# A change to a kernel

A Trainium2 kernel in raw Bass for eight cores. Each change is traced through the code before it is run; then its result is given, and at the end why.

## The inputs

From the reference program:

~~~python
D_MODEL = 2048
BATCH = 4
SEQ = 2048
DEPTH = 1
DEC_BATCH = 32
DEC_SEQ = 16
PAST_LEN = 4096
CHUNK = 64
Q_BLOCK = 128
EPS = 1e-6
MLA_HEADS = 8
Q_LORA = 512
KV_LORA = 512
NOPE_DIM = 128
ROPE_DIM = 64
V_DIM = 128
ROPE_THETA = 10000.0
MLA_SCALE = (NOPE_DIM + ROPE_DIM) ** -0.5
GLA_HEADS = 4
GLA_DK = 128
GLA_DV = 256
GATE_RANK = 16
GATE_TAU = 16.0
MLA_WIDTH = MLA_HEADS * V_DIM
GLA_WIDTH = GLA_HEADS * GLA_DV
MIX_WIDTH = MLA_WIDTH + GLA_WIDTH
IN_SPLITS = (Q_LORA, KV_LORA, ROPE_DIM, GLA_HEADS * GLA_DK, GLA_HEADS * GLA_DK, GLA_WIDTH, GATE_RANK, GLA_WIDTH)
D_IN = Q_LORA + KV_LORA + ROPE_DIM + 2 * GLA_HEADS * GLA_DK + GLA_WIDTH + GATE_RANK + GLA_WIDTH
D_FF = -(-8 * D_MODEL // (3 * 256)) * 256
PLE_DIM = 256
def setup_inputs(seed: int = 0) -> dict:
    key = jax.random.key(seed)
    ks = jax.random.split(key, 32)
    def nrm(k, shape, scale):
        return jax.random.normal(k, shape, jnp.float32) * scale
    def gain(k, n):
        return 1.0 + 0.05 * jax.random.normal(k, (DEPTH, n), jnp.float32)
    return {
        "x_prompt": nrm(ks[0], (BATCH, SEQ, D_MODEL), 1.0),
        "x_sample": nrm(ks[1], (DEC_BATCH, DEC_SEQ, D_MODEL), 1.0),
        "cache_ckv": nrm(ks[2], (DEPTH, DEC_BATCH, PAST_LEN, KV_LORA), 1.0),
        "cache_krope": nrm(ks[3], (DEPTH, DEC_BATCH, PAST_LEN, ROPE_DIM), 1.0),
        "state_gla": nrm(ks[4], (DEPTH, DEC_BATCH, GLA_HEADS, GLA_DK, GLA_DV), 2.0),
        "p_prompt": nrm(ks[5], (DEPTH, BATCH, SEQ, PLE_DIM), 1.0),
        "p_sample": nrm(ks[6], (DEPTH, DEC_BATCH, DEC_SEQ, PLE_DIM), 1.0),
        "g_pre_mix": gain(ks[7], D_MODEL),
        "w_in": nrm(ks[8], (DEPTH, D_MODEL, D_IN), D_MODEL ** -0.5),
        "g_q": gain(ks[9], Q_LORA),
        "w_uq": nrm(ks[10], (DEPTH, Q_LORA, MLA_HEADS * (NOPE_DIM + ROPE_DIM)), Q_LORA ** -0.5),
        "w_uk": nrm(ks[11], (DEPTH, KV_LORA, MLA_HEADS, NOPE_DIM), KV_LORA ** -0.5),
        "g_kv": gain(ks[12], KV_LORA),
        "w_ga": nrm(ks[13], (DEPTH, GATE_RANK, GLA_HEADS * GLA_DK), GATE_RANK ** -0.5),
        "b_ga": nrm(ks[14], (DEPTH, GLA_HEADS * GLA_DK), 0.1),
        "w_uv": nrm(ks[15], (DEPTH, KV_LORA, MLA_HEADS, V_DIM), KV_LORA ** -0.5),
        "g_gla": gain(ks[16], GLA_DV),
        "w_out": nrm(ks[17], (DEPTH, MIX_WIDTH, D_MODEL), MIX_WIDTH ** -0.5),
        "g_post_mix": gain(ks[18], D_MODEL),
        "g_pre_ffn": gain(ks[19], D_MODEL),
        "w_gate": nrm(ks[20], (DEPTH, D_MODEL, D_FF), D_MODEL ** -0.5),
        "w_up": nrm(ks[21], (DEPTH, D_MODEL, D_FF), D_MODEL ** -0.5),
        "w_down": nrm(ks[22], (DEPTH, D_FF, D_MODEL), D_FF ** -0.5),
        "g_post_ffn": gain(ks[23], D_MODEL),
        "w_ple": nrm(ks[24], (DEPTH, PLE_DIM, D_MODEL), PLE_DIM ** -0.5),
        "w_ple_gate": nrm(ks[25], (DEPTH, D_MODEL, D_MODEL), D_MODEL ** -0.5),
    }
~~~

## The kernel

This version passes the check below. Parts that the changes do not touch are left out, as marked.

~~~python
import numpy as np
import concourse.bass as bass
import concourse.mybir as mybir
from concourse.bass_utils import run_bass_kernel_spmd
from contextlib import ExitStack
F32 = mybir.dt.float32
BF16 = mybir.dt.bfloat16
AF = mybir.ActivationFunctionType
ALU = mybir.AluOpType
D = 2048
NOWN = 1088
NNAT = 2112
# ... lines 13 to 92 left out
def build_program(cf_off, cf_n, cb_off, cb_n):
# ... lines 94 to 98 left out
    x_t = din("x_t", [16, 128, 2048])
    xs_t = din("xs_t", [128, 1024])
    x_ownT = din("x_ownT", [D, NOWN])
    p_ownT = din("p_ownT", [256, NOWN])
    c_tok = din("c_tok", [32, 128, 2048])
    c_ft = din("c_ft", [32, 128, 2048])
    c_rt = din("c_rt", [32, 64, 512])
    st_in = din("st_in", [4, 4, 128, 256])
    constf = din("constf", [128, cf_n])
    constb = din("constb", [128, cb_n])
    ropek = din("ropek", [128, 17 * 128])
    ropeq = din("ropeq", [128, NOWN])
    gvec = din("gvec", [128, 74])
    w_c_t = din("w_c_t", [4, 128, 2048])
    w_kg_t = din("w_kg_t", [128, 1280])
    w_k_t = din("w_k_t", [128, 8192])
    w_v_t = din("w_v_t", [2, 128, 8192])
    w_q_t = din("w_q_t", [128, 8192])
    w_cq_t = din("w_cq_t", [4, 128, 2048])
    w_r_t = din("w_r_t", [8, 128, 2048])
    w_uq_t = din("w_uq_t", [128, 8192])
    w_uk = din("w_uk", [512, 1024])
    w_ukT = din("w_ukT", [128, 4096])
    w_uv = din("w_uv", [512, 1024])
    w_ga = din("w_ga", [17, 512])
    w_out_t = din("w_out_t", [16, 128, 2048])
    w_gu_t = din("w_gu_t", [88, 128, 2048])
    w_down_t = din("w_down_t", [16, 128, 5632])
    w_ple = din("w_ple", [256, D])
    w_pg_t = din("w_pg_t", [16, 128, 2048])
    y_outT = dout("y_outT", [D, NOWN])
    h_dram = nc.dram_tensor("h_dram", [D, NOWN], F32, kind="Internal").ap()
    ckv_outT = dout("ckv_outT", [512, NNAT])
    kr_out = dout("kr_out", [NNAT, 64])
    gp_out = dout("gp_out", [4, 128, 256])
    gs_out = dout("gs_out", [4, 4, 128, 256])
    with ExitStack() as st:
        sem = lambda name: st.enter_context(nc.semaphore(name))
        sems = lambda name, n: [sem(f"{name}{i}") for i in range(n)]
        A = Arena(nc, st, 207 * 1024)
        bank_t = [st.enter_context(nc.psum_tensor(f"ps{i}", [128, 512], F32)) for i in range(8)]
        PS = [b[:, :] for b in bank_t]
        PSB = [b[:, :].bitcast(BF16) for b in bank_t]
        GV = A.alloc((74,), F32)
        ones = A.alloc((128,), BF16)
        mix_at = A.top
        mixT = A.alloc((16, NOWN), BF16)
        D_X = A.top
        D_RING = D_X + 95744
        CF = A.alloc((cf_n,), F32)
        CB = A.alloc((cb_n,), BF16)
        junk = A.alloc((8,), F32)
        onef = A.alloc((8,), F32)
        rcol = A.alloc((17,), F32)
        rcolq = A.alloc((17,), F32)
        ckvT = A.alloc((4, NNAT), BF16)
        kgT = A.alloc((NNAT,), BF16)
        lnv = A.alloc((NOWN,), F32)
        WGA = A.alloc((512,), BF16)
        Sst = A.alloc((4, 256), F32)
        sst_at = A.top - 4096
        def cfv(name, rows=128, c0=0, c1=None):
            o, n = cf_off[name]
            return CF[0:rows, o + c0:o + (n if c1 is None else c1)]
        def cbv(name, rows=128, c0=0, c1=None):
            o, n = cb_off[name]
            return CB[0:rows, o + c0:o + (n if c1 is None else c1)]
        ident = lambda T: cbv("ident", T, 0, T)
        XT0 = A.top
        XTall = A.alloc((16, 16, 128), BF16)
        XTs = A.alloc((16, 64), BF16)
        WK = A.alloc((16, 512), BF16)
        wv_at = A.top
        WV = A.ring(2, (16, 512), BF16)
        wq_at = A.top
        WQ = A.alloc((16, 512), BF16)
        t_at = A.top
        xslot = lambda s: XTall[:, s] if s < 16 else XTs
        xgroup = lambda G, k: XTall[:, 4 * G:4 * G + 4, k, :] if G < 4 else XTs[:, k, :]
        xown = lambda G, k: (XTall.rearrange("p (a two) k t -> p a two k t", two=2)[:, 4 * G:4 * G + 4, 1, k, :]
                             if G < 2 else XTs[:, k, :])
        hole = lambda s, off, shape, dt: A.at(XT0 + s * 4096 + off, shape, dt)
# ... lines 181 to 186 stand in the diff
            inst.then_inc(a_self, 1)
            return n_self["act"]
        def dve_step(inst):
            n_self["dve"] += 1
            inst.then_inc(d_self, 1)
            return n_self["dve"]
        def after_stage(e, n):
            e.wait_ge(stage_end["act"], n)
            e.wait_ge(stage_end["dve"], n)
        pa = mix_at
        sqx_r = [A.at(wv_at + 16384 + i * 4096, (16, 128), BF16) for i in range(4)]
        WC = [A.at(pa + 8192 + i * 4096, (16, 128), BF16) for i in range(4)]
        WKG = A.at(pa + 24576, (16, 80), BF16)
        sqc = A.at(pa + 27136, (4, 512), BF16)
        rb_r = [A.at(pa + 31232, (512,), F32), A.at(sst_at, (512,), F32)]
        CBf = A.at(wv_at, (cb_n,), F32)
        ROPK = A.at(wq_at, (17, 128), F32)
        krf_r = [A.at(wq_at + 8704 + i * 1024, (4, 64), F32) for i in range(2)]
        kgb_r = [A.at(wq_at + 10752 + i * 640, (4, 80), BF16) for i in range(2)]
        rtc = A.at(wq_at + 12032, (4, 64), F32)
        rts = A.at(wq_at + 13056, (4, 64), F32)
        fnc = A.at(wq_at + 14080, (512,), F32)
        cf_r = [[A.at(x + m * 2048, (512,), F32) for m in range(4)] for x in (t_at, pa)]
        GRP = [(4 * G, 4, 128) for G in range(4)] + [(16, 1, 64)]
        W_OF = [512] * 4 + [64]
        s_x, s_wkg, s_wl = sems("x_loaded", 8), sem("kg_w_loaded"), sems("w_loaded", 16)
        s_wc, s_wk, s_wv, s_wq = s_wl[0:4], s_wl[4], s_wl[5:7], s_wl[7]
        s_sq, s_xss, s_rb, s_xg = sem("x_squared"), sem("x_sum_done"), sem("x_rstd_ready"), sem("x_gained")
        s_cm, s_sqc, s_csum, s_ct1, s_fn = (sem("ckv_done"), sem("ckv_squared"), sem("ckv_sum_done"), sem("ckv_var_ready"),
                                           sem("ckv_rms"))
        s_cfd, s_cb2, s_kg, s_kgb, s_kgt, s_kgT = (sem("ckv_normed"), sem("ckvT_ready"), sem("kg_done"), sem("kg_bf16"),
# ... lines 218 to 225 stand in the diff
                t0, w = s0 * 128, W_OF[G]
                e.wait_ge(s_kgb, G + 1)
                if ns > 1:
                    dst = kr_out[t0:t0 + w, :].rearrange("(s t) c -> t s c", t=128)
                    e.dma_start(out=dst, in_=krf_r[G % 2]).then_inc(s_kst[G % 2], 16)
                else:
                    e.dma_start(out=kr_out[t0:t0 + w, :], in_=krf_r[G % 2][0:T, 0, :]).then_inc(s_kst[G % 2], 16)
                for m in range(4):
                    e.wait_ge(s_cfd, 4 * G + m + 1)
                    e.dma_start(out=ckv_outT[m * 128:(m + 1) * 128, t0:t0 + w],
# ... lines 236 to 246 stand in the diff
            for s in range(4, 16):
                e.dma_start(out=xslot(s), in_=tile(x_t[s])).then_inc(s_x[3 + s // 4], 16)
            e.dma_start(out=XTs, in_=tile(xs_t)).then_inc(s_x[7], 16)
            e.dma_start(out=WK, in_=tile(w_k_t)).then_inc(s_wk, 16)
            e.wait_ge(s_cb, 1)
            for i in range(2):
                if i:
                    e.wait_ge(s_xss, 17)
                e.dma_start(out=WV[i], in_=tile(w_v_t[i])).then_inc(s_wv[i], 16)
            e.wait_ge(s_kst[0], 48)
            e.wait_ge(s_kst[1], 32)
            e.wait_ge(s_cfd, 20)
            e.wait_ge(s_kgt, 5)
            e.dma_start(out=WQ, in_=tile(w_q_t)).then_inc(s_wq, 16)
        def keys_transposed(e, G):
            s0, ns, T = GRP[G]
            e.wait_ge(s_kgb, G + 1)
            if G:
                e.wait_ge(s_kgT, G)
            for j in range(ns):
# ... lines 267 to 275 stand in the diff
                        e.wait_ge(s_ct1, G)
                        e.wait_ge(s_rb, G)
                    for k in range(16):
                        i = e.matmul(PS[4][:, j * 128:j * 128 + T], lhsT=ones, rhs=sqx_r[s % 4][:, k, 0:T], start=j == 0 and k == 0,
                                     stop=k == 15, skip_group_check=True)
# ... lines 281 to 291 stand in the diff
                    for k in range(16):
# ... lines 293 to 298 stand in the diff
                if G:
                    e.wait_ge(s_kgb, G)
                for j in range(ns):
                    e.matmul(PS[6][0:T, 400 + j:401 + j], lhsT=rb_r[G % 2][:, j * 128:j * 128 + T], rhs=onef[:, 0:1],
                             start=j == 0, stop=True, skip_group_check=True)
                for j in range(ns):
                    for k in range(16):
                        i = e.matmul(PS[6][0:T, j * 80:(j + 1) * 80], lhsT=xslot(s0 + j)[:, k, :], rhs=WKG[:, k, :],
                                     start=False, stop=k == 15, skip_group_check=True)
                i.then_inc(s_kg, 1)
            def latent_sums(G):
                w = W_OF[G]
                if G:
                    e.wait_ge(s_ct1, G)
                for m in range(4):
                    e.wait_ge(s_sqc, 4 * G + m + 1)
# ... lines 315 to 324 stand in the diff
                keys_gates(G)
                if G < 4:
                    x_sums(G + 1)
        def pa_act(e):
            def square(G, j):
                s0, ns, T = GRP[G]
                s = s0 + j
                if G == 0:
                    e.wait_ge(s_x[j], 16)
                elif j == 0:
                    e.wait_ge(s_x[3 + G], 16 * ns)
                if s >= 4:
                    e.wait_ge(s_xss, s - 3)
                e.activation(out=sqx_r[s % 4][:, :, 0:T], in_=xslot(s), func=AF.Square).then_inc(s_sq, 1)
            for j in range(4):
                square(0, j)
            for G, (s0, ns, T) in enumerate(GRP):
                w = W_OF[G]
                rb = rb_r[G % 2][:, 0:w]
                e.wait_ge(s_xss, s0 + ns)
                if G >= 2:
                    e.wait_ge(s_kg, G - 1)
                k = act_step(e.activation(out=rb, in_=PS[4][:, 0:w], func=AF.Ln, scale=1.0 / D, bias=EPS))
                e.wait_ge(a_self, k)
                if G < 4:
                    k = act_step(e.copy(out=lnv[:, 2 * G * 128:(2 * G + 2) * 128].rearrange("p (a t) -> p a t", t=128),
                               in_=rb.rearrange("p (a two t) -> p a two t", two=2, t=128)[:, :, 1, :]))
                else:
                    k = act_step(e.copy(out=lnv[:, 1024:1088], in_=rb))
                e.wait_ge(a_self, k)
                e.activation(out=rb, in_=rb, func=AF.Exp, scale=-0.5).then_inc(s_rb, 1)
                for m in range(4):
                    e.wait_ge(s_cm, 4 * G + m + 1)
# ... lines 358 to 369 stand in the diff
        def pa_dve(e):
            def gains(G, lo, hi):
                for s in range(GRP[G][0] + lo, GRP[G][0] + hi):
                    e.wait_ge(s_sq, s + 1)
                    for k in range(16):
                        x = xslot(s)[:, k, :]
                        i = e.tensor_scalar(out=x, in0=x, scalar1=GV[:, k:k + 1], scalar2=None, op0=ALU.mult)
                    i.then_inc(s_xg, 1)
            e.memset(ones, 1.0).then_inc(s_init, 1)
            e.memset(onef, 0.0).then_inc(s_init, 1)
            e.memset(WGA, 0.0).then_inc(s_init, 1)
# ... lines 381 to 394 stand in the diff
                e.wait_ge(s_rb, G + 1)
                k = dve_step(e.tensor_copy(out=fnc[:, 0:w], in_=PS[5][:, 0:w]))
# ... lines 397 to 404 stand in the diff
                    e.wait_ge(s_cst[G % 2], 64 * (G // 2))
# ... lines 406 to 411 stand in the diff
                e.wait_ge(d_self, k)
                if G == 0:
                    e.wait_ge(s_rope, 16)
                if G >= 2:
                    e.wait_ge(s_kgt, G - 1)
                    e.wait_ge(s_kst[G % 2], 16 * (G // 2))
                for j in range(ns):
                    P, r = PS[6][0:T, j * 80:(j + 1) * 80], rcol[0:T, s0 + j:s0 + j + 1]
                    tab = ROPK[0:T, s0 + j, :]
                    e.tensor_scalar(out=kgb[0:T, j, 64:80], in0=P[:, 64:80], scalar1=r, scalar2=None, op0=ALU.mult)
                    e.scalar_tensor_tensor(out=rtc[0:T, j, :], in0=P[:, 0:64], scalar=r, in1=tab[:, 0:64], op0=ALU.mult,
                                           op1=ALU.mult)
                    e.scalar_tensor_tensor(out=rts[0:T, j, 0:32], in0=P[:, 32:64], scalar=r, in1=tab[:, 64:96], op0=ALU.mult,
                                           op1=ALU.mult)
                    k = dve_step(e.scalar_tensor_tensor(out=rts[0:T, j, 32:64], in0=P[:, 0:32], scalar=r, in1=tab[:, 96:128],
                                                        op0=ALU.mult, op1=ALU.mult))
                e.tensor_scalar(out=rcolq[0:T, s0:s0 + ns], in0=rcol[0:T, s0:s0 + ns], scalar1=DKS, scalar2=None, op0=ALU.mult)
                e.wait_ge(d_self, k)
                k = dve_step(e.tensor_tensor(out=krf[0:T, 0:ns, :], in0=rtc[0:T, 0:ns, :], in1=rts[0:T, 0:ns, :], op=ALU.add))
                e.wait_ge(d_self, k)
                e.tensor_copy(out=kgb[0:T, 0:ns, 0:64], in_=krf[0:T, 0:ns, :]).then_inc(s_kgb, 1)
                e.wait_ge(s_kgt, G + 1)
                e.tensor_copy(out=kgT[0:80, s0 * 128:s0 * 128 + w], in_=PSB[7][0:80, 0:w]).then_inc(s_kgT, 1)
        ab = A.at(t_at, (512,), F32)
        la = A.at(t_at + 2048, (512,), F32)
        lah = A.at(t_at + 4096, (512,), BF16)
        lal = A.at(t_at + 5120, (512,), BF16)
        E2 = A.at(t_at + 6144, (512,), F32)
        eb_r = [A.at(t_at + 8192 + i * 64, (16,), F32) for i in range(2)]
        rcm = A.at(t_at + 8320, (4,), F32)
        E1 = A.at(mix_at, (512,), F32)
        E3 = A.at(mix_at + 2048, (512,), F32)
        kt_r = [A.at(mix_at + 4096 + i * 1024, (512,), BF16) for i in range(2)]
        qt = A.at(mix_at + 6144, (512,), BF16)
        Sbf = A.at(mix_at + 7168, (4, 256), BF16)
        vb_r = [A.at(mix_at + 9216 + i * 2048, (1024,), BF16) for i in range(2)]
        kq = A.at(mix_at + 13312, (1024,), BF16)
        at = A.at(mix_at + 15360, (4, 128), BF16)
        sqo = hole(0, 0, (2, 512), BF16)
        rso = hole(0, 2048, (512,), F32)
        Ssm = [hole(2 + 2 * (g % 2), 0, (4, 256), F32) for g in range(4)]
        Ssmb = [hole(10 + 2 * (g // 2), g % 2 * 2048, (4, 256), BF16) for g in range(4)]
        khm = hole(14, 0, (4, 512), BF16)
        own = lambda s: s % 2 == 1 or s == 16
        TOK = lambda s: 128 if s < 16 else 64
        n_own = lambda s: sum(1 for x in range(s + 1) if own(x))
        n_up = lambda s: 2 if s < 16 else 8
        PR = []
        for s in range(17):
            PR += [("k", s), ("v0", s), ("v1", s)]
            if s >= 1:
                PR += [("u", s - 1, i) for i in range(n_up(s - 1))]
            if own(s):
                PR.append(("q", s))
        PR += [("c", v) for v in range(4)] + [("u", 16, i) for i in range(4)] + [("c", v) for v in range(4, 8)]
        PR += [("u", 16, i) for i in range(4, 8)] + [("c", v) for v in range(8, 12)]
        PR += [("r", v) for v in range(24)] + [("n", v) for v in range(24)]
        p_at = {x: i for i, x in enumerate(PR)}
        pbank = lambda key: PS[p_at[key] % 3]
        n_v = lambda s, i: 2 * s + i + 1
        n_S = lambda s, i: 2 * s + i + 1
        s_gate, s_ln, s_la, s_cs, s_ec, s_E, s_eb = (sem("gate_done"), sem("gate_ln"), sem("la_ready"), sem("cumsum_done"),
                                                     sem("decay_cols_done"), sem("decay_ready"), sem("eb_ready"))
        s_p, s_kt, s_vb, s_qt = sem("proj_done"), sem("k_decayed"), sem("v_ready"), sem("q_decayed")
        s_tr, s_kq, s_A, s_at, s_sb = sem("qk_transposed"), sem("qkT_ready"), sem("attn_done"), sem("attn_masked"), sem("state_bf16")
        s_o, s_sqo, s_so, s_rso, s_mx = sem("o_done"), sem("o_squared"), sem("o_sum_done"), sem("o_rms"), sem("o_mixed")
        s_S, s_Ss, s_sm, s_gst = sem("state_added"), sem("state_scaled"), sems("smp_state_loaded", 4), sem("gla_stored")
        s_smb = sem("smp_state_bf16")
        def g_sp(e):
            for m in range(2):
                e.wait_ge(s_p, p_at[("v1", 2 + 2 * m)] + 1)
                e.dma_start(out=Ssm[m], in_=st_in[m].rearrange("h d v -> d h v")).then_inc(s_sm[m], 16)
            e.wait_ge(s_Ss, 8)
            e.dma_start(out=gp_out.rearrange("h d v -> d h v"), in_=Sst).then_inc(s_gst, 16)
            for g in range(4):
                e.wait_ge(s_S, n_S(16, 2 * g + 1))
                e.dma_start(out=gs_out[g].rearrange("h d v -> d h v"), in_=Ssm[g]).then_inc(s_gst, 16)
                if g < 2:
                    e.wait_ge(s_gst, 32 + 16 * g)
                    e.dma_start(out=Ssm[g + 2], in_=st_in[g + 2].rearrange("h d v -> d h v")).then_inc(s_sm[g + 2], 16)
# ... lines 492 to 510 left out
        def g_pe(e):
            def proj(name, s, w):
                T = TOK(s)
                ring_wait(e, (name, s))
                for k in range(16):
                    i = e.matmul(pbank((name, s))[0:T, :], lhsT=xslot(s)[:, k, :], rhs=w[:, k, :], start=k == 0, stop=k == 15,
# ... lines 517 to 596 left out
            def update(s, lo=0, hi=None):
# ... lines 598 to 600 left out
                for i_ in range(lo, n_up(s) if hi is None else hi):
# ... lines 602 to 614 left out
            e.wait_ge(s_cfd, 20)
# ... lines 616 to 757 left out
        def g_dve(e):
# ... lines 759 to 808 left out
            def state_add(s, lo=0, hi=None):
                e.wait_ge(s_eb, s + 1)
                for i_ in range(lo, n_up(s) if hi is None else hi):
# ... lines 812 to 891 left out
        s_bf, s_cqc, s_rsq = sem("own_free"), sem("cq_copied"), sem("rstd_own_ready")
        s_cqs, s_cqv, s_cqr, s_cqn = sem("cq_sum_done"), sem("cq_var_ready"), sem("cq_rms"), sem("cq_normed")
        s_silr = sem("r_silu")
        s_tr2, s_rg, s_px, s_qr = sem("r_scaled"), sem("r_gated"), sem("q_rope_done"), sem("q_rope_ready")
# ... lines 896 to 920 left out
        def own_latents(e, lo, hi):
            for v in range(lo, hi):
# ... lines 923 to 938 left out
        def own_squares(e, lo, hi):
            for v in range(lo, hi):
# ... lines 941 to 955 left out
        def own_copies(e, lo, hi):
            for v in range(lo, hi):
# ... lines 958 to 971 left out
        def own_normed(e, gi):
# ... lines 973 to 975 left out
            for m in range(4):
                i = e.scalar_tensor_tensor(out=c_qnT[:, m, t0:t0 + N], in0=cqf_r[gi % 2][m][:, 0:N], scalar=GV[:, 32 + m:33 + m],
# ... lines 978 to 1021 left out
        def q_dve(e):
# ... lines 1023 to 1034 left out
            for v in range(24):
# ... lines 1036 to 1040 left out
                e.scalar_tensor_tensor(out=m, in0=sgb_r[v % 2][:, 0:N], scalar=GV[:, 36 + f % 2:37 + f % 2], in1=m,
# ... lines 1042 to 1104 left out
        for t, (a, s) in enumerate(SETS):
            if t + 3 < NS:
                ring_use.append(("sc", t + 3))
            if expand_after(a, s) is not None:
                ring_use.append(("ex", a // 2 + 1, expand_after(a, s)))
            x = step_after(a, s)
            if x is not None:
# ... lines 1112 to 1119 left out
        s_qlat, s_qs, s_qm = sem("qlat_done"), sem("qlat_ready"), sem("q_new_ready")
        s_ex, s_exK, s_exV = sem("expanded"), sem("K_ready"), sem("V_ready")
        s_sc, s_exp, s_msk, s_pv, s_fin = sem("scores_done"), sem("exp_ready"), sem("masked"), sem("pv_done"), sem("mla_mixed")
        s_ofr, s_sfr, s_rl = sem("o_copied"), sem("sum_logged"), sem("sum_inverse_ready")
        s_ct, s_T, s_tA, s_tD = sems("cache_loaded", 4), sem("transposed"), sem("trans_copied_act"), sem("trans_copied_dve")
        s_cT = sems("cacheT_loaded", 3)
        s_ssc, s_nb, s_sP, s_al = sem("smp_scores_done"), sem("smp_max_ready"), sem("smp_exp_ready"), sem("smp_alpha_ready")
        s_pvs, s_acc, s_son, s_uv, s_uvA = (sem("smp_pv_done"), sem("smp_acc_ready"), sem("smp_on_ready"), sem("smp_uv_done"),
                                           sem("smp_mixed"))
# ... lines 1129 to 1165 left out
        def c_pe(e):
# ... lines 1167 to 1181 left out
            def scores(t):
                a, s = SETS[t]
                v, h, lo = v_at[("sc", t)], a // 2, lo_of(a, s)
# ... lines 1185 to 1187 left out
                e.matmul(SC[v % 4][:, lo:512], lhsT=K_r[h % 2][:, ks], rhs=q_nopeT[:, h, q_cols(a, s)], start=True, stop=False,
                         skip_group_check=True)
                e.matmul(SC[v % 4][:, lo:512], lhsT=kgT[:, ks], rhs=q_ropeT[:, h, q_cols(a, s)], start=False,
                         stop=True, skip_group_check=True).then_inc(s_sc, 1)
            def pv(t):
                a, s = SETS[t]
                h, lo, last = a // 2, lo_of(a, s), s == 8 * (a % 2) + 7
# ... lines 1195 to 1203 left out
                p = P_r[t % 4][:, lo:512]
                e.matmul(PS[3][:, lo:512], lhsT=V_r[h % 2][:, s, :], rhs=p, start=s == 0, stop=last, skip_group_check=True)
                e.matmul(PS[4][:, lo:512], lhsT=cbv("ones0") if s == 0 else ones, rhs=p, start=s == 0, stop=last, skip_group_check=True).then_inc(s_pv, 1)
# ... lines 1207 to 1241 left out
            def sample_values(x):
                s_ = seq_ending(x)
                if s_ is not None:
# ... lines 1245 to 1264 left out
            def sample_outputs(x):
                s_ = seq_ending(x)
                if s_ is not None:
# ... lines 1268 to 1297 left out
            for t, (a, s) in enumerate(SETS):
# ... lines 1299 to 1301 left out
                if expand_after(a, s) is not None:
                    expand(a // 2 + 1, expand_after(a, s))
                if step_at(t) is not None:
                    sample_step(step_at(t))
                if step_at(t - 1) is not None:
                    sample_values(step_at(t - 1))
                if step_at(t - 2) is not None:
# ... lines 1309 to 1318 left out
        trans_of_end = lambda x: [u_at[("OT", seq_ending(x))]] if seq_ending(x) is not None else []
        def c_act(e):
            def exp_set(t):
                a, s = SETS[t]
                lo, v = lo_of(a, s), v_at[("sc", t)]
# ... lines 1324 to 1326 left out
                e.activation(out=P_r[t % 4][:, lo:512], in_=SC[v % 4][:, lo:512], func=AF.Exp,
# ... lines 1328 to 1363 left out
            def sample_outputs(x):
                s_ = seq_ending(x)
                if s_ is not None:
# ... lines 1367 to 1378 left out
            for t, (a, s) in enumerate(SETS):
# ... lines 1380 to 1384 left out
                if k is not None and k < 4:
                    k_copy(a // 2 + 1, k)
                if step_at(t) is not None:
                    sample_step(step_at(t))
                if step_at(t - 1) is not None:
                    sample_values(step_at(t - 1))
                if step_at(t - 2) is not None:
                    sample_outputs(step_at(t - 2))
            e.wait_ge(s_pv, NS)
            e.copy(out=junk[:, 0:1], in_=GV[:, 0:1]).then_inc(stage_end["act"], 1)
        def c_dve(e):
# ... lines 1396 to 1474 left out
            for t, (a, s) in enumerate(SETS):
# ... lines 1476 to 1482 left out
                if k is not None and k >= 4:
                    v_copy(a // 2 + 1, k)
                if step_at(t) is not None:
                    sample_step(step_at(t))
                if step_at(t - 1) is not None:
# ... lines 1488 to 1519 left out
        abr = lambda lo, hi: [(d, c) for d in range(lo, hi) for c in "ABR"]
        skew = lambda lo, hi: [(d, "A") for d in range(lo, hi)] + [(d, c) for d in range(lo, hi) for c in "BR"]
# ... lines 1522 to 1531 left out
        before = [max([u for u in range(t) if place[u] == place[t]], default=-1) for t in range(152)]
# ... lines 1533 to 1541 left out
        s_plw = sem("ple_loaded")
        n_loads = lambda p: w_loads_before(p) + sum(1 for t in range(152) if place[t] == p)
        s_wd, s_om, s_ev, s_sum = sem("d_w_done"), sem("out_done"), sem("out_copied"), sem("sum_done")
        s_rs, s_h, s_hsq, s_hsum, s_f = sem("rstd_ready"), sem("h_ready"), sem("h_squared"), sem("h_sum_done"), sem("f_ready")
        s_xr, s_hst = sems("res_loaded", 5), sem("h_stored")
        s_ff, s_silu, s_gu = sem("ff_done"), sem("silu_ready"), sem("gated_ready")
        s_om2, s_ev2, s_sum2, s_h2, s_h2b = (sem("down_done"), sem("down_copied"), sem("sum2_done"), sem("h2_ready"),
                                             sem("h2_bf16"))
        s_g, s_sig, s_gz, s_y, s_ys = sem("pg_done"), sem("sig_ready"), sem("pg_free"), sem("y_ready"), sem("y_stored")
# ... lines 1551 to 1560 left out
        def d_sp(e):
            def res_load(n, src):
                cs, w = gcols(n)
                j = x_sem(n) if src is x_ownT else n % 4
                e.dma_start(out=x_place(n)[:, 0:w] if src is x_ownT else hr_r[j][:, 0:w],
# ... lines 1566 to 1620 left out
        def d_pe(e):
            def sums_at(seq, ix):
                lo = max([x for x in range(ix) if seq[x][1] != "R"], default=0)
                return range(lo, ix)
# ... lines 1625 to 1732 left out
        def d_act(e):
            def rstd(r, parts, lo, hi):
# ... lines 1735 to 1737 left out
                e.activation(out=r[:, lo:hi], in_=r[:, lo:hi], func=AF.Exp, scale=-0.5).then_inc(s_rs, 1)
# ... lines 1739 to 1748 left out
            def evac(seq, ix, view, om, w_done, ring, done, copied):
# ... lines 1750 to 1755 left out
                if seq is WSEQ and c == "B" and d >= 7:
# ... lines 1757 to 1821 left out
        def d_dve(e):
            def scaled(n, view, g0, rstd, r):
                e.wait_ge(s_rs, r)
                return dve_step(e.scalar_tensor_tensor(out=view(n), in0=view(n), scalar=GV[:, g0 + n % 16:g0 + n % 16 + 1],
# ... lines 1826 to 1831 left out
            def h_tiles(lo, hi, r):
                k = scaled(lo, hview, 38, rs, r)
                for n in range(lo, hi):
                    k2 = scaled(n + 1, hview, 38, rs, r) if n + 1 < hi else 0
                    residual(n, k, hview, x_place(n), x_sem(n), x_loads(n), s_h)
                    k = k2
            def h2_tiles(lo, hi, r):
                k = scaled(lo, foview, 54, rs2, r)
                for n in range(lo, hi):
                    k2 = scaled(n + 1, foview, 54, rs2, r) if n + 1 < hi else 0
                    residual(n, k, foview, hr_r[n % 4], n % 4, h_loads(n), s_h2)
                    k = k2
            def f_tiles(lo, r):
                e.wait_ge(s_rs, r)
                for n in range(lo, lo + 16):
                    i = e.scalar_tensor_tensor(out=fT[:, n % 16, gcols(n)[0]], in0=hview(n),
                                               scalar=GV[:, 16 + n % 16:17 + n % 16], in1=rs_of(n), op0=ALU.mult, op1=ALU.mult)
# ... lines 1849 to 1921 left out
def _prep_inputs(inp):
# ... lines 1923 to 1931 left out
    gvec = np.concatenate([g("g_pre_mix").reshape(16, 128).T, g("g_pre_ffn").reshape(16, 128).T,
# ... lines 1933 to 1941 left out
    shared = {
        "gvec": f32(gvec),
# ... lines 1944 to 1955 left out
    for c in range(8):
# ... lines 1957 to 1962 left out
        m["x_t"] = f32(slots.reshape(16, 128, 16, 128).transpose(0, 3, 2, 1).reshape(16, 128, 2048))
# ... lines 1964 to 1985 left out
def kernel(**inp):
# ... lines 1987 to 1989 left out
    R = res.results
# ... lines 1991 to 2016 left out
~~~

## The check

Each version is built for the chip and then run in the instruction-level simulator with its race detector on. The run must end, and the outputs must be finite and agree with the reference within bounds. A version can fail by a data race, a semaphore race, a deadlock, NaN or inf, wrong values, a read of memory that it has not written, or a refusal by the build. The simulator fills memory that was never written with NaN and refuses most reads of bytes that still belong to an earlier tile.

## Change 1, to the kernel above

~~~diff
--- before.py
+++ after.py
@@ -181,6 +181,7 @@
         a_self, d_self = sem("act_step"), sem("dve_step")
         n_self = {"act": 0, "dve": 0}
         stage_end = {e: sem(f"stage_end_{e}") for e in ("act", "dve")}
+        s_gv = sem("gains_loaded")
         s_const, s_cb, s_init = sem("const_loaded"), sem("const_bf16"), sem("zeroed")
         def act_step(inst):
             n_self["act"] += 1
@@ -218,8 +219,9 @@
                                                    sem("kg_transposed"), sem("kgT_ready"))
         s_cst, s_kst, s_rope = sems("ckv_stored", 2), sems("kr_stored", 2), sem("rope_table_loaded")
         def pa_sp(e):
+            e.dma_start(out=GV, in_=gvec).then_inc(s_gv, 16)
+            e.wait_ge(s_sq, 3)
             e.dma_start(out=CBf, in_=constb).then_inc(s_const, 16)
-            e.dma_start(out=GV, in_=gvec).then_inc(s_const, 16)
             e.dma_start(out=CF, in_=constf).then_inc(s_const, 16)
             e.dma_start(out=ROPK, in_=ropek.rearrange("p (s c) -> p s c", c=128)).then_inc(s_rope, 16)
             for G, (s0, ns, T) in enumerate(GRP):
@@ -236,11 +238,12 @@
                                 in_=cf_r[G % 2][m][:, 0:w]).then_inc(s_cst[G % 2], 16)
         def pa_pool(e):
             tile = lambda w: w.rearrange("p (k c) -> p k c", k=16)
+            for s in range(2):
+                e.dma_start(out=xslot(s), in_=tile(x_t[s])).then_inc(s_x[s], 16)
             for m in range(4):
-                if m < 2:
-                    for s in (2 * m, 2 * m + 1):
-                        e.dma_start(out=xslot(s), in_=tile(x_t[s])).then_inc(s_x[s], 16)
                 e.dma_start(out=WC[m], in_=tile(w_c_t[m])).then_inc(s_wc[m], 16)
+            for s in range(2, 4):
+                e.dma_start(out=xslot(s), in_=tile(x_t[s])).then_inc(s_x[s], 16)
             e.dma_start(out=WKG, in_=tile(w_kg_t)).then_inc(s_wkg, 16)
             e.wait_ge(s_init, 3)
             e.dma_start(out=WGA[64:81, :], in_=w_ga).then_inc(s_wkg, 16)
@@ -267,9 +270,9 @@
                 i = e.transpose(out=PSB[7][0:80, j * 128:j * 128 + T], in_=kgb_r[G % 2][0:T, j, :], identity=ident(T))
             i.then_inc(s_kgt, 1)
         def pa_pe(e):
-            def x_sums(G):
+            def x_sums(G, lo=0, hi=None):
                 s0, ns, T = GRP[G]
-                for j in range(ns):
+                for j in range(lo, ns if hi is None else hi):
                     s = s0 + j
                     e.wait_ge(s_sq, s + 1)
                     if j == 0 and G:
@@ -281,11 +284,8 @@
                     i.then_inc(s_xss, 1)
             def latents(G):
                 for m in range(4):
-                    if G == 0:
-                        e.wait_ge(s_wc[m], 16)
-                    else:
-                        e.wait_ge(s_cfd, 4 * (G - 1) + m + 1)
-                    if G and m == 2:
+                    e.wait_ge(s_cfd, 4 * (G - 1) + m + 1)
+                    if m == 2:
                         if G == 1:
                             e.wait_ge(s_cb, 1)
                         keys_transposed(e, G - 1)
@@ -293,6 +293,15 @@
                         i = e.matmul(PS[m][:, 0:W_OF[G]], lhsT=WC[m][:, k, :], rhs=xgroup(G, k), start=k == 0, stop=k == 15,
                                      skip_group_check=True)
                     i.then_inc(s_cm, 1)
+            def first_latents(s, n):
+                e.wait_ge(s_xg, s + n)
+                for m in range(4):
+                    e.wait_ge(s_wc[m], 16)
+                    for k in range(16):
+                        i = e.matmul(PS[m][:, s * 128:(s + n) * 128], lhsT=WC[m][:, k, :], rhs=XTall[:, s:s + n, k, :],
+                                     start=s == 0 and k == 0, stop=k == 15, skip_group_check=True)
+                    if s + n == 4:
+                        i.then_inc(s_cm, 1)
             def keys_gates(G):
                 s0, ns, T = GRP[G]
                 e.wait_ge(s_rb, G + 1)
@@ -315,10 +324,15 @@
                     i = e.matmul(PS[5][:, 0:w], lhsT=ones, rhs=sqc[:, m, 0:w], start=m == 0, stop=m == 3, skip_group_check=True)
                 i.then_inc(s_csum, 1)
             e.wait_ge(s_init, 5)
-            x_sums(0)
+            x_sums(0, 0, 2)
+            first_latents(0, 2)
+            x_sums(0, 2, 4)
+            first_latents(2, 1)
+            first_latents(3, 1)
             for G in range(5):
                 e.wait_ge(s_xg, sum(GRP[g][1] for g in range(G + 1)))
-                latents(G)
+                if G:
+                    latents(G)
                 latent_sums(G)
                 if G == 0:
                     e.wait_ge(s_wkg, 32)
@@ -358,12 +372,17 @@
                     if G:
                         e.wait_ge(s_csum, G)
                     e.activation(out=sqc[:, m, 0:w], in_=PS[m][:, 0:w], func=AF.Square).then_inc(s_sqc, 1)
-                    if G < 4 and m < GRP[G + 1][1]:
+                    if 0 < G < 4 and m < GRP[G + 1][1]:
                         square(G + 1, m)
+                if G == 0:
+                    square(1, 0)
                 e.wait_ge(s_ct1, G + 1)
                 k = act_step(e.activation(out=fnc[:, 0:w], in_=fnc[:, 0:w], func=AF.Ln, scale=1.0 / 512, bias=EPS2))
                 e.wait_ge(a_self, k)
                 e.activation(out=fnc[:, 0:w], in_=fnc[:, 0:w], func=AF.Exp, scale=-0.5).then_inc(s_fn, 1)
+                if G == 0:
+                    for j in range(1, 4):
+                        square(1, j)
                 for m in range(4):
                     e.wait_ge(s_cfd, 4 * G + m + 1)
                     e.copy(out=ckvT[:, m, s0 * 128:s0 * 128 + w], in_=cf_r[G % 2][m][:, 0:w]).then_inc(s_cb2, 1)
@@ -381,14 +400,16 @@
             e.memset(kgT[64:128, :], 1.0).then_inc(s_init, 1)
             e.wait_ge(s_init, 2)
             e.memset(onef[0:1, :], 1.0).then_inc(s_init, 1)
-            e.wait_ge(s_const, 48)
+            e.wait_ge(s_gv, 16)
+            gains(0, 0, 4)
+            e.wait_ge(s_const, 32)
             e.tensor_copy(out=CB, in_=CBf).then_inc(s_cb, 1)
-            gains(0, 0, 4)
             for G, (s0, ns, T) in enumerate(GRP):
                 w = W_OF[G]
                 n = GRP[G + 1][1] if G < 4 else 0
+                n0 = 1 if G == 0 else n - 1
                 if n > 1:
-                    gains(G + 1, 0, n - 1)
+                    gains(G + 1, 0, n0)
                 e.wait_ge(s_csum, G + 1)
                 if G:
                     e.wait_ge(s_cfd, 4 * G)
@@ -397,8 +418,8 @@
                 e.wait_ge(d_self, k)
                 e.scalar_tensor_tensor(out=fnc[:, 0:w], in0=PS[4][:, 0:w], scalar=EPS * 512 / D, in1=fnc[:, 0:w], op0=ALU.mult,
                                        op1=ALU.add).then_inc(s_ct1, 1)
-                if n:
-                    gains(G + 1, n - 1, n)
+                if n and G:
+                    gains(G + 1, n0, n)
                 e.wait_ge(s_fn, G + 1)
                 if G >= 2:
                     e.wait_ge(s_cb2, 4 * (G - 1))
@@ -406,6 +427,8 @@
                 for m in range(4):
                     e.scalar_tensor_tensor(out=cf_r[G % 2][m][:, 0:w], in0=PS[m][:, 0:w], scalar=GV[:, 70 + m:71 + m],
                                            in1=fnc[:, 0:w], op0=ALU.mult, op1=ALU.mult).then_inc(s_cfd, 1)
+                if G == 0:
+                    gains(1, n0, n)
                 e.wait_ge(s_kg, G + 1)
                 krf, kgb = krf_r[G % 2], kgb_r[G % 2]
                 k = dve_step(e.tensor_copy(out=rcol[0:T, s0:s0 + ns], in_=PS[6][0:T, 400:400 + ns]))
~~~

### Trace

1. The hunks in order:
 - New semaphore `s_gv`.
 - `pa_sp`: GV goes first on `s_gv`; then `e.wait_ge(s_sq, 3)`; CBf and CF stay on `s_const`.
 - `pa_pool`: the order becomes x slots 0 and 1, WC 0 to 3, x slots 2 and 3.
 - `x_sums` takes a range `lo, hi`; PS[4], `s_xss`.
 - `latents` loses its G == 0 branch; `first_latents` fills PS[0..3] in pieces; `s_xg`, `s_wc`, `s_cm`.
 - The PE opening interleaves two `x_sums` calls with three `first_latents` calls.
 - `pa_act`: for G = 0, `square(1, 0)` moves after the four latent squares, and `square(1, 1..3)` after `s_fn`.
 - `pa_dve`: `gains(0, 0, 4)` moves before the CB cast; the waits become `s_gv` 16 and `s_const` 32; `gains(1, ...)` is split 1 + 3, the 3 after `s_cfd`.

2. Constants. GV is written under `then_inc(s_gv, 16)`. Its first printed reader is `gains`, behind `e.wait_ge(s_gv, 16)` on DVE. The later GV read in `pa_dve` (`GV[:, 70 + m:71 + m]`) follows on the same queue, after the wait. Is 32 the right total on `s_const`? Two DMAs remain at 16 each, and the wait needs the full sum, so both have landed; the Trainium skill's DMA page warns that a partial sum does not prove that a DMA has landed when two DMAs in flight share a semaphore, and 32 of 32 is not partial. CB is then cast from a landed CBf. Any other waiter on 48 would hang, but the printed lines have none; users in omitted later stages cannot be seen.

3. Does SP's new wait close a cycle? `s_sq` 3 needs `square(0, 0..2)` on ACT. Those wait only on `s_x[0..2]`, which Pool loads before any wait of its own. `s >= 4` is false there, so there is no `s_xss` wait. ACT needs nothing from SP at that point. CBf lands later, `s_cb` rises later, and its takers are Pool before WV and PE at `G == 1, m == 2`. Neither feeds the squares. No cycle here.

4. Loads. Each of `s_x[0..3]` still gets one increment of 16, and each `s_wc[m]` gets one. Pool reaches `e.wait_ge(s_init, 3)` only after issuing all of these, and the DVE memsets that raise it precede DVE's first wait on loads. Slots 4 to 15 follow, so `s_x[4]` reaches 64 without depending on `s_cb`.

5. PE opening. `x_sums(0, 0, 2)` waits `s_sq` 1 and 2, and writes PS[4] columns 0:256 with start at j = 0, k = 0. `x_sums(0, 2, 4)` has j = 2 and 3, so no start; columns 256:512 have clear bits and are overwritten on their first k. `s_xss` ends at 4, as ACT's `e.wait_ge(s_xss, s0 + ns)` requires.

6. `first_latents(0, 2)`: waits `s_xg` 2. DVE raises `s_xg` once per slot after its 16 gain writes, with slots in order, so slots 0 and 1 are complete. `s_wc[m]` 16 covers the weights. Output PS[m][:, 0:256], rhs two slots of 128, 256 columns. Start fires at s = 0, k = 0, clearing the bank's bits over all four quadrants, since M is 128. `first_latents(2, 1)` writes columns 256:384 with start False: is it added to junk? The PSUM page of the Trainium skill says such a matmul overwrites where the bit is clear; those columns were cleared by the start and no matmul has set them since. Its k = 0 overwrites, k = 1..15 add. `first_latents(3, 1)` does columns 384:512 the same way. Only the first piece has a start, so no partial sum loses its bits; the columns are disjoint, and every piece is finished before the next begins. The total is 512 columns, exactly one bank.

7. When may others read PS[m]? `s_cm` rises only for `s + n == 4`, on the last k of each m: m = 0 gives 1, through m = 3 giving 4. ACT waits `4 * G + m + 1`, that is 1 to 4. While PE works on PS[1], ACT may read PS[0], another bank. ACT's Ln reads PS[4], which PE leaves alone until `x_sums(1)`, behind `s_ct1` 1 and `s_rb` 1. PE's MATMULs complete in order, so the m = 0 increment also covers the two earlier pieces.

8. Gains against readers of raw x. DVE overwrites slot s after `s_sq` s + 1, thus after ACT read it; `x_sums` reads `sqx_r`, not x. PE reads x only after `s_xg`. In-place scaling is thereby ordered on both sides, also for slots 5 to 7 in their later position: PE meets `s_xg` 8 before `latents(1)`.

9. Circularity around G = 0, by hand. ACT: Ln and Exp give `s_rb` 1; four squares raise `s_sqc` to 4; `square(1, 0)` wants `s_x[4]` 64 and `s_xss` 1, both independent; `s_sq` becomes 5. DVE: after CB, `gains(1, 0, 1)` waits `s_sq` 5, which ACT reaches without DVE beyond the gains of group 0. Then `s_csum` 1 comes from PE `latent_sums(0)`, needing `s_sqc` 4. DVE raises `s_ct1` 1. ACT raises `s_fn` 1 before `square(1, 1..3)`. DVE writes cf, `s_cfd` 4, then `gains(1, 1, 4)` waits `s_sq` 6 to 8. ACT's three squares wait `s_xss` 2, 3, 4, already 4. ACT then waits `s_cfd` 1 to 4, raised before those gains. PE `keys_gates(0)` needs `s_rb` 1 and `s_wkg` 32, giving `s_kg` 1. The chain runs through.

10. Next trip. PE `x_sums(1)` needs `s_sq` 5 to 8: supplied. Then `s_xg` 8: supplied. `latents(1)` waits `s_cfd` 1 to 4; at m = 2 it waits `s_cb` 1 and `s_kgb` 1. DVE reaches `s_kgb` 1 after `s_kg` 1 with no need of group 1 latents. DVE then waits `s_kgt` 1, from that same transpose, whose predecessors on PE (m = 0 and 1) are free. No loop.

11. Middle and last trips. G = 1: ACT `0 < 1 < 4` keeps `square(2, m)`, wanting `s_xss` 5 to 8 from `x_sums(1)`, already queued ahead. DVE has n0 = 3, the old split. G = 3: n = 1, n0 = 0, the first gains is skipped by `n > 1`, and `gains(4, 0, 1)` runs after `s_ct1`. G = 4: n = 0, neither runs. Total `s_xg` is 17, equal to PE's last wait.

12. Buffer reuse. `sqx_r[0]` is rewritten by `square(1, 0)` after `s_xss` 1, when PE finished reading slot 0; slots 1 to 3 likewise at 2, 3, 4. CBf's region is at `wv_at`; WV[0] waits `s_cb`, now later but still after the cast, and WV[1] waits `s_xss` 17. Could CBf meet `sqx_r` at `wv_at + 16384`? That placement is unchanged, and `cb_n` is not printed; the delayed DMA adds no smaller bound.

13. Legality. `XTall[:, s:s + n, k, :]` has the same form as the `xgroup` operand, with n for 4, bf16 from SBUF into fp32 PSUM. `scalar1=GV[:, k:k + 1]` is an fp32 column as before.

14. The forecast is a clean run. The riskiest new access is the startless write of `first_latents` into columns 256:512; the clear at `start=s == 0 and k == 0` on the whole bank closes it, and `if s + n == 4` holds readers back. The residual doubt is a hidden `s_const` user.

Verdict before the run: it passes the check (chance of passing: 90 in 100).

### Result

The version passed the check.

## Why change 1 passed

A near version failed with a semaphore race:

~~~text
SemaphoreRace: SP (I-48) increments semaphore 104:const_loaded from 16 to 32 and is not ordered after DVE (I-18715)'s wait for it >= 16, which can be met by SP (I-46) (incremented it to 16) and also by this update: on hardware the wait may pass after either.
~~~

From that version to this one:

~~~diff
--- before.py
+++ after.py
@@ -182,4 +182,5 @@
         n_self = {"act": 0, "dve": 0}
         stage_end = {e: sem(f"stage_end_{e}") for e in ("act", "dve")}
+        s_gv = sem("gains_loaded")
         s_const, s_cb, s_init = sem("const_loaded"), sem("const_bf16"), sem("zeroed")
         def act_step(inst):
@@ -219,5 +220,5 @@
         s_cst, s_kst, s_rope = sems("ckv_stored", 2), sems("kr_stored", 2), sem("rope_table_loaded")
         def pa_sp(e):
-            e.dma_start(out=GV, in_=gvec).then_inc(s_const, 16)
+            e.dma_start(out=GV, in_=gvec).then_inc(s_gv, 16)
             e.wait_ge(s_sq, 3)
             e.dma_start(out=CBf, in_=constb).then_inc(s_const, 16)
@@ -400,7 +401,7 @@
             e.wait_ge(s_init, 2)
             e.memset(onef[0:1, :], 1.0).then_inc(s_init, 1)
-            e.wait_ge(s_const, 16)
+            e.wait_ge(s_gv, 16)
             gains(0, 0, 4)
-            e.wait_ge(s_const, 48)
+            e.wait_ge(s_const, 32)
             e.tensor_copy(out=CB, in_=CBf).then_inc(s_cb, 1)
             for G, (s0, ns, T) in enumerate(GRP):
~~~

The riskiest place is the order of the constant loads, now that `gains(0, 0, 4)` reads GV before the CB cast. What keeps it right is that GV's load has its own count: `e.dma_start(out=GV, in_=gvec).then_inc(s_gv, 16)`, met by `e.wait_ge(s_gv, 16)`. One DMA raises `s_gv`, so 16 can only mean that GV landed. On `s_const` two DMAs remain, CBf and CF, and `e.wait_ge(s_const, 32)` asks for their whole sum, so no later increment can stand in for an earlier one.

The near version left GV on `s_const` and waited `e.wait_ge(s_const, 16)` in front of the gains. The message names that wait as DVE (I-18715), met by SP (I-46) and also by SP (I-48), likely the loads of GV and CBf. `e.wait_ge(s_sq, 3)` stands between them, but it follows ACT's squares and nothing ties it to DVE's wait or to GV's arrival. The rule comes from the message; the Trainium skill's DMA page gives the chip's side: when two DMAs in flight share a semaphore, the later one's early engine completions can fill the count of the earlier. On a chip the near version could therefore scale x by a GV not yet landed (not run).

The trace in hindsight. The forecast was right. Step 2 decided it: one DMA on `s_gv`, and "32 of 32 is not partial" on `s_const`; it cited the same shared-semaphore warning that the near version's message bears out. Step 14 ranked the startless write of `first_latents` as the greater risk; step 6 closes that by the whole-bank clear at `start=s == 0 and k == 0`. The pass settles step 14's doubt about a hidden `s_const` user for the simulated run. Step 12 rested on the unprinted `cb_n`, for the distance from CBf to `sqx_r`; the pass shows no fault there in the simulator.

To carry over. When a change makes one of several loads on a shared semaphore needed earlier than the rest, check that the early wait counts a semaphore raised by that load alone, and that the remaining wait equals the full sum of the loads left on the shared one, unless each increment that a wait does not count is ordered after that wait or after the increments that it counts.
